# A change to a kernel

A Trainium2 kernel in Tile. Each change is traced through the code before it is run; then its result is given, and at the end why.

## The inputs

From the reference program:

~~~python
D_MODEL = 1024
BATCH = 1
SEQ = 512
DEPTH = 2
HEAD_DIM = 64
N_HEADS = 16
D_MIX = N_HEADS * HEAD_DIM
N_HEADS_A = 8
N_KV_A = 2
WINDOW = 128
N_HEADS_B = 4
MOBA_BLOCK = 256
MOBA_TOPK = 3
N_HEADS_C = 4
C_KV_LATENT = 128
N_IDX_HEADS = 4
IDX_DIM = 64
DSA_TOPK = 256
D_FF = 2816
N_BUCKETS = 32
MAX_DISTANCE = 128
RMS_EPS = 1e-6
Q_BLOCK = 128
A_Q = N_HEADS_A * HEAD_DIM
A_KV = N_KV_A * HEAD_DIM
B_QKV = N_HEADS_B * HEAD_DIM
C_Q = N_HEADS_C * HEAD_DIM
C_QIDX = N_IDX_HEADS * IDX_DIM
COL_SIZES = (A_Q, A_KV, A_KV, B_QKV, B_QKV, B_QKV, C_Q, C_KV_LATENT, C_QIDX, IDX_DIM, N_IDX_HEADS)
D_IN = A_Q + 2 * A_KV + 3 * B_QKV + C_Q + C_KV_LATENT + C_QIDX + IDX_DIM + N_IDX_HEADS
GRID_W = 64
CTX_LEN = 256
A_HEADS = 8
A_KV_HEADS = 2
A_WINDOW = 128
A_BLOCK = 128
B_HEADS = 8
NA_ROWS = 8
NA_COLS = 16
QA_W = A_HEADS * HEAD_DIM
KVA_W = A_KV_HEADS * HEAD_DIM
QKVB_W = B_HEADS * HEAD_DIM
EVEN_IN = QA_W + 2 * KVA_W + 3 * QKVB_W
EVEN_OUT = (A_HEADS + B_HEADS) * HEAD_DIM
def setup_inputs(seed=0):
    out = dict(first_inputs(seed))
    for name, value in second_inputs(seed + 1).items():
        if name != "x":
            out[name + "_2"] = value
    return out
def setup_inputs(seed=0):
    import zlib
    import numpy as np
    out = dict(_drawn_inputs(seed))
    spreads = {}
    factors = {'attn_sinks': 8.0,
     'kv_norm_c': 4.72,
     'norm_mix_2': 6.447,
     'a_q_norm_2': 8.0,
     'a_k_norm_2': 8.0,
     'a_sink_2': 8.0,
     'b_q_norm_2': 8.0,
     'b_k_norm_2': 8.0,
     'b_rpb_2': 8.0,
     'o_qa_norm_2': 8.0,
     'o_kva_norm_2': 6.425,
     'o_qn_nope_2': 8.0,
     'o_qn_rope_2': 8.0,
     'o_kn_nope_2': 8.0,
     'o_kn_rope_2': 8.0}
    for name, (base, spread) in spreads.items():
        noise = np.random.default_rng([zlib.crc32(name.encode()), seed]).standard_normal(out[name].shape)
        drawn = base * np.exp(spread * noise) if base else spread * noise
        out[name] = jnp.asarray(drawn.astype(out[name].dtype))
    for name, factor in factors.items():
        out[name] = (out[name] * factor).astype(out[name].dtype)
    return out
~~~

## The kernel

This version passes the check below. Parts that the changes do not touch are left out, as marked.

~~~python
import math
from contextlib import ExitStack, contextmanager
import numpy as np
import concourse.bass as bass
import concourse.tile as tile
from concourse import mybir
F32 = mybir.dt.float32
F32R = mybir.dt.float32r
I32 = mybir.dt.int32
AF = mybir.ActivationFunctionType
OP = mybir.AluOpType
PSUM = bass.MemoryType.PSUM
DRAM = bass.MemoryType.DRAM
D = 1024
T = 512
TC = 256
TT = T + TC
# ... lines 18 to 20 left out
LOW = -3e38
# ... lines 22 to 36 left out
CCOL = {}
# ... lines 38 to 40 left out
    CCOL[_n] = (NCST, _w)
# ... lines 42 to 67 left out
    for base, k0, nk in ((16, 8, 32), (0, 0, 24), (48, 40, 24)):
        c0 = np.clip(base + cq - 8, 0, 48)
        ck = k0 + np.arange(nk)
        ok = (ck[None, :] >= c0[:, None]) & (ck[None, :] < c0[:, None] + 16)
        ms.append(np.repeat(np.where(ok, 0.0, NEG).astype(np.float32), 8, axis=1))
# ... lines 73 to 93 left out
        self.x, self.c0, self.m, self.cond, self.name = x, c0, m, cond, name
        self.xs = self.acc = self.y = self.R = None
        self.fixed = False
    def chunk(self, d):
        return self.x[:, d, self.c0:self.c0 + self.m]
class Net:
    def __init__(self, tc, ins, out, stop=None, only2=False):
        self.tc, self.nc, self.ins, self.out, self.stop = tc, tc.nc, ins, out, stop
# ... lines 102 to 105 left out
    def mm(self, ps, lhsT, rhs, start, stop):
        self.nc.tensor.matmul(ps, lhsT, rhs, start=start, stop=stop)
# ... lines 108 to 118 left out
    def lo(self, out, x, hi):
        self.nc.vector.tensor_tensor(out, x, hi.bitcast(F32), op=OP.subtract)
    def weights(self, src, kc, m=128):
        nc = self.nc
        raw = self.wraw.tile([128, kc * m], F32, name="wraw")
        nc.sync.dma_start(raw if len(src.shape) == 2 else raw.rearrange("p (d c) -> p d c", d=src.shape[1]), src)
        hi = self.whi.tile([128, kc * m], F32R, name="whi")
        nc.scalar.copy(hi, raw)
        lo = self.wlo.tile([128, kc * m], F32R, name="wlo")
        self.lo(lo, raw, hi)
        return [(hi[:, k * m:(k + 1) * m], lo[:, k * m:(k + 1) * m]) for k in range(kc)]
    def psum(self, name="mm", n=512):
        return self.pp.tile([128, n], F32, name=name, bufs=self.banks[name])
    def tmp(self, n=512):
        return self.tp.tile([128, n], F32, name="t", bufs=self.tbufs)
    def pump(self, n=1):
        for _ in range(n):
# ... lines 136 to 144 left out
    def vec(self, name, i=0, n=1):
        c = VCOL[name] + i
        return self.vecs[:, c:c + n]
# ... lines 148 to 151 left out
        for _ in range(3):
# ... lines 153 to 157 left out
    def rstd_y(self, acc, nt, dim, tag="mm"):
        nc = self.nc
        ps = self.psum(tag)
# ... lines 161 to 167 left out
    def rstd_rows(self, y, nt, tag="mm"):
        R = self.rp.tile([128, nt * 128], F32, name="R%d" % nt)
        for j0 in range(0, nt, 4):
# ... lines 171 to 180 left out
    def consts(self, es):
        nc, tc = self.nc, self.tc
        cp = es.enter_context(tc.tile_pool(name="consts", bufs=1))
# ... lines 184 to 188 left out
        self.c_E = cp.tile([4, 128], F32R, name="E4")
        with tc.tile_pool(name="set", bufs=1, side="right", reuse_waits="tile") as sp:
# ... lines 191 to 195 left out
        self.c_ones = self.cst("ones", cp)
        self.mod = cp.tile([128, 2, 48, 2], F32, name="mod")
        self.ones = cp.tile([128, 1], F32, name="ones")
# ... lines 199 to 232 left out
        with self.tc.tile_pool(name="ps", bufs=1, space=PSUM, reuse_waits="tile") as self.pp:
            yield
    def pipeline(self, units):
        depth = max(len(u) for u in units)
        for t in range(len(units) + depth - 1):
            for k in range(depth):
# ... lines 239 to 255 stand in the diff
        for i, _ in enumerate(main):
            want = total * (i + 1) // n
            while done < want and next(fill, False) is not False:
                done += 1
            done = max(done, want)
    def push(self, d, g):
        nc = self.nc
        x = self.x[:, d, :]
        hi = self.xsp.tile([128, T], F32R, name="xs")
        nc.scalar.activation(hi, x, AF.Copy, scale=self.vecs[:, g + d:g + d + 1])
        lo = self.xsp.tile([128, T], F32R, name="xs")
# ... lines 267 to 269 left out
        sq = self.tmp()
# ... lines 271 to 278 left out
    def residual(self, d, ps, scale, g):
        self.nc.vector.scalar_tensor_tensor(self.x[:, d, :], ps, scale, self.x[:, d, :], op0=OP.mult, op1=OP.add)
        if g == "final":
# ... lines 282 to 285 left out
            else:
                sq = self.tmp()
# ... lines 288 to 294 left out
    def ffn(self, l, which, nxt, hook=None):
        nc = self.nc
        gu, dn = self.ins["gu%d" % which], self.ins["dn%d" % which]
        with ExitStack() as es:
            ap = es.enter_context(self.tc.tile_pool(name="act", bufs=20, reuse_waits="tile"))
            es.enter_context(self.psums(mm=8))
            cond = es.enter_context(self.tc.tile_pool(name="cond", bufs=1, reuse_waits="tile"))
# ... lines 302 to 361 left out
    def pv(self, o_ps, blocks, vs):
        for b, (pt, v) in enumerate(zip(blocks, vs)):
            self.mm(o_ps, pt, v, b == 0, b == len(blocks) - 1)
# ... lines 365 to 372 left out
        ps = self.psum("pt")
        for c in range(nh // 2):
            nc.tensor.transpose(ps[:, c * 128:(c + 1) * 128], o[:, c * 128:(c + 1) * 128], self.ident)
        src = ps[:, :nh * 64].rearrange("p (c q) -> p c q", q=128)
        hi, lo = dst
        nc.scalar.copy(hi[:, :, cols], src)
        nc.vector.tensor_tensor(lo[:, :, cols], src, hi[:, :, cols].bitcast(F32), op=OP.subtract)
    def mixer1(self, l, nxt):
        nc, tc = self.nc, self.tc
        win, wo = self.ins["win"], self.ins["wo"]
        with ExitStack() as es:
            ap = es.enter_context(tc.tile_pool(name="act", bufs=1, reuse_waits="tile"))
            self.op = es.enter_context(tc.tile_pool(name="mtmp", bufs=1, reuse_waits="tile"))
# ... lines 386 to 389 left out
            def proj(b, dst, scale=1.0):
# ... lines 391 to 399 left out
                if R is None:
                    wait.append((dst, p, scale))
# ... lines 402 to 414 left out
            def new(name, *shape, dt=F32, bufs=1):
                return ap.tile([128, *shape], dt, name=name, bufs=bufs)
# ... lines 417 to 512 left out
                    u["pt"] = ptb = self.op.tile([128, 512], F32, name="ptb", bufs=2)
# ... lines 514 to 652 left out
                w = self.wraw.tile([128, D], F32, name="wraw")
# ... lines 654 to 692 left out
        new = not s.fixed
# ... lines 694 to 706 left out
        for _ in range(delay):
            yield
        s.y = self.rstd_y(s.acc, s.m // 128, D)
        for _ in range(gap):
# ... lines 711 to 737 left out
        for _ in norm:
            pass
    def mlp2(self, l, sts, first, tail):
# ... lines 741 to 744 left out
        with ExitStack() as es:
            ap = es.enter_context(self.tc.tile_pool(name="act", bufs=20, reuse_waits="tile"))
# ... lines 747 to 782 left out
            def down(g):
                xss = [hidden(g, s) for s in sts]
                for d in range(8):
# ... lines 786 to 791 left out
                    if g == 3 and tail is None:
                        nc.sync.dma_start(self.out[d], sts[0].chunk(d))
            start()
            for g in range(4):
                for f in range(max(8 * g + (1 if g else 0), 2), 8 * g + 8):
                    up(f)
                if g < 3:
                    up(8 * g + 8)
                if g < 3 or tail is None:
# ... lines 801 to 809 stand in the diff
        v, y, w = self.small("hv", 16), self.small("hy", 16), self.small("hw", 16)
        v, y, w = v[:, :m], y[:, :m], w[:, :m]
        nc.vector.tensor_scalar(v, ps[:, :m], EPS, None, op0=OP.add)
        self.rsqrt(y, v, w)
        ys = self.sm.tile([128, nt, 4], F32R, name="ys%d" % nt)
        y3 = y.rearrange("p (j c) -> p j c", c=2)
        nc.vector.tensor_scalar(ys[:, :, 0:2], y3, qscale, None, op0=OP.mult)
# ... lines 817 to 828 stand in the diff
        return rows
    def cst(self, name, pool, rows=128):
        c, n = CCOL[name]
        t = pool.tile([rows, n], F32, name="c_" + name)
        self.nc.scalar.dma_start(t, self.ins["cst"][:rows, c:c + n])
        return t
    def bands(self, n):
        return [(512 * j, min(512 * j + 512, n)) for j in range((n + 511) // 512)]
    def even_mixer(self, lat, ctx, pre, xc_pool):
        nc, tc, ins = self.nc, self.tc, self.ins
# ... lines 839 to 845 stand in the diff
            def new(p, name, *shape, dt=F32, bufs=1, rows=128):
# ... lines 847 to 860 stand in the diff
                    if b in pre:
                        st["ps"] = pre[b]
                    else:
                        w = self.weights(ins["ewin"][b], 8)
                        st["ps"] = [self.psum(), self.psum()]
                        for k, _ in enumerate(self.lin(w, [lat.xs, ctx.xs], [st["ps"][0], st["ps"][1][:, :TC]])):
                            if k % 2:
# ... lines 868 to 878 stand in the diff
                            s = s.rearrange("p (r c) -> p c r", r=8)
                        nc.scalar.activation(d, s, AF.Copy, scale=gain)
# ... lines 881 to 910 stand in the diff
                            d = d.rearrange("p (c r) -> p c r", r=8)
                            s = s.rearrange("p (r c) -> p c r", r=8)
                        nc.vector.tensor_copy(d, s)
                    st["t"] = t
                return proj(b, [evac, lambda st: finish(st["t"], b)])
            def tr(out, in_):
                nc.tensor.transpose(out, in_, self.ident[:in_.shape[0], :in_.shape[0]])
            def va_t(t, b):
                for j0, k in ((0, 4), (4, 2)):
# ... lines 920 to 926 stand in the diff
                for j, s in enumerate((64, 192, 320, 512)):
                    tr(p[:, j * 128:(j + 1) * 128], t[:, s:s + 128])
                nc.scalar.copy(vb[:, 0:4, c], p.rearrange("p (a b) -> p a b", b=128))
                p = self.psum("pt")
                tr(p[:, 0:128], t[:, 640:768])
                tr(p[:64, 128:256], t[:, 0:64])
                tr(p[:64, 256:384], t[:, 448:512])
# ... lines 934 to 950 stand in the diff
                def __getitem__(job, k):
                    if k not in job.t:
                        job.t[k] = self.psum("o") if k == "o" else self.small(k)
                    return job.t[k]
            def attend(job, j, n, make, blocks, sk, fin):
                u = {}
                def s1():
                    u["s"] = s = new(wp, "s", 640, bufs=2)
                    src, mx = make(s)
                    nm = job["nm"][:, j:j + 1]
# ... lines 961 to 980 left out
                def s3():
# ... lines 982 to 984 left out
                    if fin is not None:
                        if sk is not None:
                            e = job["e"]
                            nc.vector.tensor_add(e, job["nm"], sinkp)
                            nc.scalar.activation(e, e, AF.Exp)
                            nc.vector.tensor_add(job["den"], job["den"], e)
                        nc.vector.reciprocal(job["den"], job["den"])
                        u["o"] = self.o_norm(job["o"], job["den"], 8)
                def s4():
                    p = self.psum("pt")
                    for c in range(4):
                        tr(p[:, c * 128:(c + 1) * 128], u["o"][:, c * 128:(c + 1) * 128])
                    fin(p)
                return [s1, s2, s3] + ([s4] if fin is not None else [])
            def out_a(c0):
                def f(p):
# ... lines 1001 to 1040 stand in the diff
                    job = Job()
                    for c, b in order_a:
                        j, rows = 2 * c + b, slice(64 * b, 64 * b + 64)
                        q = kq[rows, c, T + t * 128:T + (t + 1) * 128]
                        def make(s, q=q, rows=rows, c=c, job=job, j=j):
                            p = self.psum("s")
                            self.mm(p[:, :256], q, kk(rows, c), True, True)
                            mx = job["mx"][:, j:j + 1]
                            nc.vector.tensor_reduce(out=mx, in_=p[:, :256], op=OP.max, axis=mybir.AxisListType.X)
                            return p[:, :256], mx
                        us.append(attend(job, j, 256, make, [(k * 128, 128, vf(k, c, b)) for k in range(2)],
# ... lines 1052 to 1063 stand in the diff
            zero = new(pb, "zero", 256)
            nc.vector.memset(zero, 0.0)
            bias = [new(pb, "bias%d" % k, 8, n) for k, n in enumerate((256, 192, 192))]
            rpb = ins["rpb"]
# ... lines 1068 to 1085 left out
                def f(p):
                    for c in range(4):
                        s = p[:, c * 128:(c + 1) * 128]
                        hi, lo = ob[c][perm_j is None]
                        if perm_j is None:
                            dh, dl = hi[:, c0:c0 + 128], lo[:, c0:c0 + 128]
                        else:
                            s = s.rearrange("p (c r) -> p r c", r=8)
                            dh, dl = [t.rearrange("p (r c) -> p r c", c=64)[:, :, 16 * perm_j:16 * perm_j + 16]
                                      for t in (hi, lo)]
                        nc.scalar.copy(dh, s)
                        nc.vector.tensor_tensor(dl, s, dh.bitcast(F32), op=OP.subtract)
# ... lines 1098 to 1109 left out
                    def make(s, q=q, rows=rows, c=c, h=h, k0=k0, k1=k1, nl=nl, kind=kind, job=job):
                        p = self.psum("s")
                        self.mm(p[:, :nl], q, kb[rows, c, k0:k1], True, True)
                        self.mm(p[:, nl:nl + 256], q, kb[rows, c, T:TT], True, True)
                        mx, mx2 = job["mx"][:, h:h + 1], job["mx2"][:, h:h + 1]
                        nc.vector.tensor_tensor_reduce(s[:, :nl], p[:, :nl], bias[kind][:, h, :], 1.0, LOW,
                                                       op0=OP.add, op1=OP.max, accum_out=mx)
                        nc.vector.tensor_tensor_reduce(s[:, nl:nl + 256], p[:, nl:nl + 256], zero, 1.0, mx,
                                                       op0=OP.add, op1=OP.max, accum_out=mx2)
                        return s[:, :nl + 256], mx2
# ... lines 1120 to 1129 left out
            def fill_b():
                for c in range(4):
                    oah.append(split())
                    for s, (hi, lo) in zip((lat, ctx), oah[-1]):
                        src = oa[:, c, :T] if s is lat else oa[:, c, T:]
# ... lines 1135 to 1148 left out
            for h in range(8):
                if h in (3, 6):
                    next(fb)
                bias_of(h)
            self.weave(self.pipeline(units_b), sum(map(len, units_b)), fb, 12)
            for _ in fb:
                pass
            self.tail = lambda d, s: (wout(d, 4), [o[s is ctx] for o in ob])
# ... lines 1157 to 1163 stand in the diff
            def new(p, name, *shape, dt=F32, bufs=1, rows=128):
                return p.tile([rows, *shape], dt, name=name, bufs=bufs)
            cq = [[new(mp, "cq%d%d" % (c, s), T, dt=F32R) for s in range(2)] for c in range(3)]
            ckv = [[new(mp, "ckv%d%d" % (c, s), TT, dt=F32R) for s in range(2)] for c in range(2)]
            kt = [[[new(mp, "kt%d%d%d" % (a, b, s), TT, dt=F32R) for s in range(2)] for b in range(2)] for a in range(2)]
            s1 = es.enter_context(ExitStack())
            tp = self.rp = pool(s1, "odt")
            self.rowp = tp
# ... lines 1172 to 1174 left out
            def proj(b, sts):
                w = self.weights(ins["owin"][b], 8)
                ps = [self.psum()[:, :s.m] for s in sts]
                for _ in self.lin(w, [s.xs for s in sts], ps):
                    pass
                return ps
            def evac(b, g, ps):
                n = sum(p.shape[1] for p in ps)
                r = raw[b] = new(tp, "raw%d" % b, n)
                sq = new(tp, "sq", n, bufs=2) if g in acc else new(tp, "acc" + g, n)
# ... lines 1185 to 1216 left out
            of_pool = right.enter_context(tc.tile_pool(name="of", bufs=1, side="right", reuse_waits="tile"))
            of = of_pool.tile([128, 8, T], F32, name="of")
            gp = right.enter_context(tc.tile_pool(name="grp", bufs=1, side="right", reuse_waits="tile"))
# ... lines 1220 to 1237 left out
                    def mm(k):
                        if k == 0:
                            st["p"] = self.psum()
                        self.mm(st["p"], ckv[k][0][:, ts], w[k][0], k == 0, False)
                        self.mm(st["p"], ckv[k][0][:, ts], w[k][1], False, False)
                        self.mm(st["p"], ckv[k][1][:, ts], w[k][0], False, k == 1)
# ... lines 1244 to 1270 left out
                    def mm(k):
                        if k == 0:
                            st["p"] = self.psum()[:, :384]
                        self.mm(st["p"], cq[k][0][:, ts], w[k][0], k == 0, False)
                        self.mm(st["p"], cq[k][0][:, ts], w[k][1], False, False)
                        self.mm(st["p"], cq[k][1][:, ts], w[k][0], False, k == 2)
# ... lines 1277 to 1359 left out
            with ExitStack() as s2:
# ... lines 1361 to 1383 left out
                    def turn(g):
                        p = self.psum()
                        for b in range(2):
                            for e in range(2):
                                nc.tensor.transpose(p[:, b * 256 + e * 128:b * 256 + e * 128 + 128],
                                                    u[e][:, (2 * g + b) * 128:(2 * g + b + 1) * 128], self.ident)
                        hi, lo = [new(tp, n, 512, dt=F32R, bufs=3) for n in ("ph", "pl")]
                        nc.scalar.copy(hi, p)
                        self.lo(lo, p, hi)
                        u["p", g] = hi, lo
                    def pv(g):
                        o = o_ps[:, ip * 256:(ip + 1) * 256]
                        for b in range(2):
                            for x in range(2):
                                self.mm(o, vhl[h // 4][:, 2 * g + b, h % 4, :], u["p", g][x][:, b * 256:(b + 1) * 256],
                                        g + b + x == 0, g + b + x == 4)
                        if g == 2:
                            r, q = slice(64 * hh, 64 * hh + 64), slice(64 - 64 * hh, 128 - 64 * hh)
                            t = new(tp, "sh", 256, bufs=2)
                            nc.scalar.copy(t[r], o[q])
                            nc.vector.tensor_add(of[r, c, ip * 256:(ip + 1) * 256], o[r], t[r])
# ... lines 1405 to 1444 left out
                prev = late = None
                for n in range(34):
                    cur = attend(n // 2, n % 2, jobs[n // 4]) if n < 32 else None
                    if n % 8 == 0 and n < 32:
                        for _ in fill:
                            pass
                        fill = chain(*[f(x) for f, x, _ in ahead[n // 8]])
                    for kind, g in (("s", 0), ("t", 0), ("o", 2), ("s", 1), ("t", 1), ("o", 0), ("t", 2), ("o", 1)):
# ... lines 1453 to 1458 left out
                        elif kind == "o" and g == 2 and late:
                            late[2](2)
                            if n % 4 == 1:
                                fill = chain(finish(n // 4 - 1, jobs[n // 4 - 1]), fill)
                        next(fill, None)
                    prev, late = cur, prev
                for _ in fill:
                    pass
            xp = pool(es, "os")
            for c in range(5, 8):
                hi, lo = [new(xp, "os%d%d" % (c, i), T, dt=F32R) for i in range(2)]
                nc.scalar.copy(hi, of[:, c, :])
                self.lo(lo, of[:, c, :], hi)
                os_.append((hi, lo))
            right.close()
        return os_
    def dump(self):
        for c in range(8):
# ... lines 1477 to 1483 stand in the diff
            self.dp = pool("scratch", 1, space=DRAM)
            self.sm = pool("sm", 4)
            self.xp = pool("x", 1)
            self.accp = pool("acc", 1, side="right", reuse_waits="tile")
            self.wraw, self.whi, self.wlo = pool("wraw", 3), pool("whi", 2), pool("wlo", 2)
            self.x = self.xp.tile([128, 8, T], F32, name="x")
            self.lat, self.ctx = Stream(self.x, 0, T, 0, "lat"), Stream(None, 0, TC, 1, "ctx")
            self.xs_stack = es.enter_context(ExitStack())
# ... lines 1492 to 1501 left out
    def prepare_ctx(self, es):
        nc, ctx = self.nc, self.ctx
        pool = es.enter_context(self.tc.tile_pool(name="ctx0", bufs=1, reuse_waits="tile"))
        ctx.x = pool.tile([128, 8, TC], F32, name="xc0")
        nc.scalar.dma_start(ctx.x, self.ins["ctxT"].rearrange("c p m -> p c m"))
        def steps():
# ... lines 1508 to 1514 left out
            while True:
                keep = self.rp, self.xsp
# ... lines 1517 to 1523 left out
    def block1(self):
        nc, tc, ins = self.nc, self.tc, self.ins
        with ExitStack() as e1:
            pool = lambda name, bufs, **k: e1.enter_context(tc.tile_pool(name=name, bufs=bufs, **k))
            eb = e1.enter_context(ExitStack())
            bt = eb.enter_context(tc.tile_pool(name="bias", bufs=1, side="right"))
# ... lines 1530 to 1539 left out
            self.rp = pool("R", 2, reuse_waits="tile")
            self.xsp = pool("xs", 16, reuse_waits="tile")
            self.tbufs = 3
            self.tp = pool("tmp", 3, reuse_waits="tile")
# ... lines 1544 to 1563 left out
    def enter2(self):
        nc, lat, ctx, ins = self.nc, self.lat, self.ctx, self.ins
        ws = [self.weights(ins["ewin"][b], 8) for b in range(2)]
        pl = [self.psum() for _ in ws]
# ... lines 1568 to 1586 left out
        lat.R = self.rstd_rows(y12, 4, "pt")
# ... lines 1588 to 1592 left out
        if not self.only2:
            R = self.rstd_rows(y, 4, "pt")
            for d in range(8):
                nc.vector.scalar_tensor_tensor(self.x[:, d, :], self.x[:, d, :], self.vec("final_norm", d), R,
                                               op0=OP.mult, op1=OP.mult)
        return {b: [pl[b], pc[b]] for b in range(2)}
    def block2(self):
        nc, tc, ins = self.nc, self.tc, self.ins
        lat, ctx = self.lat, self.ctx
        with ExitStack() as e2:
# ... lines 1603 to 1609 stand in the diff
                self.xsp = self.xsp2
                with ExitStack() as c0, self.psums(mm=8):
# ... lines 1612 to 1619 stand in the diff
                        self.square_acc(lat, d)
            self.xsp = self.xsp2
            with self.psums(mm=3, s=2, pt=2, o=1):
                with tc.tile_pool(name="R0", bufs=2, reuse_waits="tile") as self.rp:
                    pre = self.enter2()
# ... lines 1625 to 1630 stand in the diff
            self.by_stream((lat, ctx), self.tail, 0, 16, self.normalise(lat, 0, 1, 4, 4), 2)
            if self.stop == "m2_0":
                return self.dump()
            self.mlp2(0, (lat, ctx), (lat, ctx), self.normalise(lat, 1, 0, 2, 2))
            if self.stop == "mlp_0":
                return self.dump()
            with ExitStack() as eo:
                ws = [self.weights(ins["owin"][b], 8) for b in (3, 4)]
# ... lines 1639 to 1651 left out
                xp = open_(eo, "xs1")
                lat.xs = [[xp.tile([128, T], F32R, name="xs%d%d" % (d, i)) for i in range(2)] for d in range(8)]
# ... lines 1654 to 1664 left out
def layout(inputs):
    f = {k: np.asarray(v) for k, v in inputs.items()}
    a = {}
    def blocks(w):
        *b, K, M = w.shape
        w = w.reshape(*b, K // 128, 128, M // 128, 128)
        n = len(b)
        w = w.transpose(*range(n), n + 2, n + 1, n, n + 3)
        return np.ascontiguousarray(w.reshape(*b, M // 128, 128, K))
# ... lines 1674 to 1684 left out
    qa, ka, va, qb, kb, vb, qc, ckv, qi, ki, wi = [w[:, :, o[i]:o[i + 1]] for i in range(11)]
    pair = np.concatenate([np.r_[h * 64:(h + 1) * 64] for c in range(4) for h in (c, c + 4)])
# ... lines 1687 to 1710 left out
    put("o_kr", np.concatenate([gr, gr[swap], gr, gr[swap]]).reshape(128, 1))
    a["vecs"] = v
    a["cst"] = constants()
    a["ctxT"] = np.ascontiguousarray(f["ctx_2"][0].T.reshape(8, 128, TC))
    a["cond"] = np.concatenate([f["c_2"], f["c_ctx_2"][None]])
    a["ada_w"] = np.ascontiguousarray(f["ada_w_2"].transpose(0, 2, 1).reshape(2, 48, 128, D))
    a["mlp_w1"], a["mlp_w2"] = blocks(f["mlp_w1_2"]), blocks(f["mlp_w2_2"])
# ... lines 1718 to 1726 stand in the diff
    kr = w[:, 640:]
    a["owin"] = blocks(np.concatenate([w[:, :640], kr, kr[:, swap], kr, kr[:, swap]], axis=1))
    w = f["o_w_uq_2"][0].reshape(3, 128, 4, 4, 96)
    w = np.concatenate([w[..., :64].reshape(3, 128, 4, 256), w[..., 64:].reshape(3, 128, 4, 128)], axis=3)
# ... lines 1731 to 1733 left out
    a["owo"] = blocks(f["o_w_out_2"][0])
    return a
def kernel(**inputs):
# ... lines 1737 to 1740 left out
    ins = {k: nc.dram_tensor("in_" + k, v.shape, mybir.dt.from_np(v.dtype), kind="ExternalInput").ap()
# ... lines 1742 to 1747 left out
~~~

## The check

Each version is built for the chip and then run in the instruction-level simulator with its race detector on. The run must end, and the outputs must be finite and agree with the reference within bounds. A version can fail by a data race, a semaphore race, a deadlock, NaN or inf, wrong values, a read of memory that it has not written, or a refusal by the build. The simulator fills memory that was never written with NaN and refuses most reads of bytes that still belong to an earlier tile. Tile gives a tile its slot at its first write; tiles of one tag take their slots in the order in which the code first writes them, while other ready work may be reordered; a deadlock over slots is found when the kernel is built.

## Change 1, to the kernel above

~~~diff
--- before.py
+++ after.py
@@ -239,17 +239,14 @@
                 if 0 <= t - k < len(units) and k < len(units[t - k]):
                     units[t - k][k]()
                     yield
-    def pipeline2(self, units):
+    def skewed(self, units, t0, t1):
         depth = max(len(u) for u in units)
-        for t in range(len(units) + depth - 1):
+        for t in range(t0, t1):
             for k in range(depth):
                 if 0 <= t - k < len(units) and k < len(units[t - k]):
-                    u = units[t - k]
-                    g = u[k]()
+                    g = units[t - k][k]()
                     if g is not None:
                         yield from g
-                    if k == len(u) - 1:
-                        self.fin.add(id(u))
                     yield
     def weave(self, main, n, fill, total):
         done = 0
@@ -801,9 +798,9 @@
                     down(g)
             if tail is not None:
                 self.by_stream(sts, lambda d, s: (weights(d, 3), hidden(3, s)), l, 40, tail, 2)
-    def head_stats(self, sq, ones, nt, qscale):
+    def head_stats(self, sq, ones, nt, qscale, tag="mm"):
         nc = self.nc
-        ps = self.psum()
+        ps = self.psum(tag)
         for j in range(nt):
             self.mm(ps[:, 2 * j:2 * j + 2], sq[:, j * 128:(j + 1) * 128], ones, True, True)
         m = 2 * nt
@@ -817,12 +814,12 @@
         nc.vector.scalar_tensor_tensor(ys[:, :, 2:4], y3, qscale, ys[:, :, 0:2].bitcast(F32),
                                        op0=OP.mult, op1=OP.subtract)
         return ys
-    def head_rows(self, ys, nt):
+    def head_rows(self, ys, nt, tag="mm"):
         nc = self.nc
         rows = self.rowp.tile([4, nt * 128], F32R, name="rows")
         for j0 in range(0, nt, 4):
             k = min(4, nt - j0)
-            pr = self.psum()
+            pr = self.psum(tag)
             for j in range(k):
                 nc.tensor.transpose(pr[:4, j * 128:(j + 1) * 128], ys[:, j0 + j, :].bitcast(F32), self.ident)
             nc.scalar.copy(rows[:, j0 * 128:(j0 + k) * 128], pr[:4, :k * 128])
@@ -839,7 +836,9 @@
         with ExitStack() as es:
             pool = lambda stack, name, **k: stack.enter_context(tc.tile_pool(name=name, bufs=1, reuse_waits="tile", **k))
             mp = pool(es, "ev")
-            wp = self.op = pool(es, "evtmp")
+            kept = self.dp.tile([8, 128, T], F32, name="kept")
+            for d in range(8):
+                nc.sync.dma_start(kept[d], lat.chunk(d))
             pa_stack = es.enter_context(ExitStack())
             pa = pool(pa_stack, "eva")
             self.rowp = pa_stack.enter_context(tc.tile_pool(name="rows", bufs=1, reuse_waits="tile"))
@@ -847,14 +846,17 @@
                 return p.tile([rows, *shape], dt, name=name, bufs=bufs)
             kb, qb, vb = new(mp, "kb", 4, TT), new(mp, "qb", 4, TT), new(mp, "vb", 7, 512)
             oa = new(mp, "oa", 4, TT)
-            cos, sin, perm = self.cst("cos", pa), self.cst("sin", pa), self.cst("perm", pa)
+            perm = self.cst("perm", pa)
             mask_a = self.cst("mask_a", pa)
             sink = new(pa, "sink", 8)
             nc.scalar.dma_start(sink, bass.AP(tensor=ins["a_sink"].tensor, offset=0, ap=[[0, 128], [1, 8]]))
-            sinkp = new(pa, "sinkp", 8)
-            for b in range(2):
-                nc.vector.tensor_copy(sinkp[:, b::2], sink[:, 4 * b:4 * b + 4])
-            qa, ka, va = new(pa, "qa", 4, TT), new(pa, "ka", TT), new(pa, "va", 6, 128)
+            room = self.xp.tile([128, 8, T], F32, name="x").rearrange("p d m -> p (d m)")
+            ka = [[room[:, (2 * b + i) * TT:(2 * b + i + 1) * TT].bitcast(F32R) for i in range(2)] for b in range(2)]
+            cos, sin = [room[:, 4 * TT + i * T:4 * TT + (i + 1) * T] for i in range(2)]
+            for n, t in (("cos", cos), ("sin", sin)):
+                nc.scalar.dma_start(t, ins["cst"][:, CCOL[n][0]:CCOL[n][0] + T])
+            va = new(pa, "va", 6, 2, 128, dt=F32R)
+            qa = {}
             def proj(b, fin):
                 st = {}
                 def mm():
@@ -868,11 +870,12 @@
                                 yield
                     fin[0](st)
                 return [mm] + [(lambda f=f: f(st)) for f in fin[1:]]
-            def qk(b, dst, gain, qscale, rope, colmajor):
+            def qk(b, dst, gain, qscale, keep, colmajor):
                 def evac(st):
-                    sq = new(pa, "w768", TT, bufs=4)
+                    st["d"] = new(pa, "qk", TT, bufs=2) if keep else dst
+                    sq = new(pa, "w768", TT, bufs=2)
                     for (c0, c1), p in zip(self.bands(TT), st["ps"]):
-                        d = dst[:, c0:c1]
+                        d = st["d"][:, c0:c1]
                         s = p[:, :c1 - c0]
                         if colmajor and c0 == 0:
                             d = d.rearrange("p (c r) -> p c r", r=8)
@@ -881,30 +884,30 @@
                         nc.scalar.activation(sq[:, c0:c1], p[:, :c1 - c0], AF.Square)
                     st["sq"] = sq
                 def stats(st):
-                    st["y"] = self.head_stats(st["sq"], self.c_ones[:, 0:2], 6, qscale)
+                    st["y"] = self.head_stats(st["sq"], self.c_ones[:, 0:2], 6, qscale, "pt")
                 def rows(st):
-                    st["rows"] = self.head_rows(st["y"], 6)
+                    st["rows"] = self.head_rows(st["y"], 6, "pt")
                 def final(st):
                     for c0, c1 in self.bands(TT):
-                        p = self.psum()
+                        p = self.psum("pt")
                         r = st["rows"][:, c0:c1]
                         if colmajor and c0 == 0:
                             r = r.rearrange("p (r c) -> p c r", r=8)
                             self.mm(p[:, :c1 - c0].rearrange("p (c r) -> p c r", r=8), self.c_E, r, True, True)
                         else:
                             self.mm(p[:, :c1 - c0], self.c_E, r, True, True)
-                        nc.vector.tensor_mul(dst[:, c0:c1], dst[:, c0:c1], p[:, :c1 - c0])
+                        nc.vector.tensor_mul(st["d"][:, c0:c1], st["d"][:, c0:c1], p[:, :c1 - c0])
                 def rotate(st):
-                    p = self.psum()
-                    self.mm(p, perm, dst[:, :T], True, True)
-                    t = new(pa, "w768", TT, bufs=4)
+                    p, d = self.psum("pt"), st["d"]
+                    self.mm(p, perm, d[:, :T], True, True)
+                    t = new(pa, "w768", TT, bufs=2)
                     nc.vector.tensor_mul(t[:, :T], p, sin)
-                    nc.vector.tensor_mul(dst[:, :T], dst[:, :T], cos)
-                    nc.vector.tensor_add(dst[:, :T], dst[:, :T], t[:, :T])
-                return proj(b, [evac, stats, rows, final] + ([rotate] if rope else []))
+                    nc.vector.tensor_mul(d[:, :T], d[:, :T], cos)
+                    nc.vector.tensor_add(d[:, :T], d[:, :T], t[:, :T])
+                return proj(b, [evac, stats, rows, final] + ([rotate, lambda st: dst(st["d"])] if keep else []))
             def vproj(b, finish):
                 def evac(st):
-                    t = new(pa, "w768", TT, bufs=4)
+                    t = new(pa, "w768", TT, bufs=2)
                     for (c0, c1), p in zip(self.bands(TT), st["ps"]):
                         d, s = t[:, c0:c1], p[:, :c1 - c0]
                         if finish is not va_t and c0 == 0:
@@ -920,7 +923,24 @@
                     p = self.psum("pt")
                     for j in range(k):
                         tr(p[:, j * 128:(j + 1) * 128], t[:, (j0 + j) * 128:(j0 + j + 1) * 128])
-                    nc.scalar.copy(va[:, j0:j0 + k, :].rearrange("p a b -> p (a b)"), p[:, :k * 128])
+                    src = p[:, :k * 128].rearrange("p (j b d) -> p j b d", b=2, d=64)
+                    hi, lo = va[:, j0:j0 + k, :, :64], va[:, j0:j0 + k, :, 64:]
+                    nc.scalar.copy(hi, src)
+                    nc.vector.tensor_tensor(lo, src, hi.bitcast(F32), op=OP.subtract)
+            def half(b):
+                return slice(64 * b, 64 * b + 64)
+            def keys(t):
+                for b in range(2):
+                    for r in (b, 1 - b):
+                        nc.scalar.copy(ka[b][0][half(r)], t[half(b)])
+                        nc.vector.tensor_tensor(ka[b][1][half(r)], t[half(b)], ka[b][0][half(b)].bitcast(F32), op=OP.subtract)
+            def queries(c):
+                def f(t):
+                    qa[c] = [new(pa, "qa%d" % e, TT, dt=F32R, bufs=2) for e in range(2)]
+                    for e in range(2):
+                        nc.scalar.copy(qa[c][e][half(e)], t[half(e)])
+                        nc.vector.tensor_tensor(qa[c][e][half(1 - e)], t[half(e)], qa[c][e][half(e)].bitcast(F32), op=OP.subtract)
+                return f
             def vb_t(t, b):
                 c = slice((b - 6) * 128, (b - 5) * 128)
                 p = self.psum("pt")
@@ -934,17 +954,145 @@
                 nc.scalar.copy(vb[:, 4, c], p[:, 0:128])
                 nc.vector.tensor_copy(vb[:64, 5:7, c], p[:64, 128:384].rearrange("p (a b) -> p a b", b=128))
             va_u = vproj(0, va_t)
-            ka_u = qk(1, ka, self.vec("a_k"), 1.0, True, False)
-            qa_u = [qk(2 + c, qa[:, c, :], self.vec("a_q"), 0.125, True, False) for c in range(4)]
+            ka_u = qk(1, keys, self.vec("a_k"), 1.0, True, False)
+            qa_u = [qk(2 + c, queries(c), self.vec("a_q"), 0.125, True, False) for c in range(4)]
             vb_u = [vproj(6 + c, vb_t) for c in range(4)]
             kb_u = [qk(10 + c, kb[:, c, :], self.vec("b_k"), 1.0, False, True) for c in range(4)]
             qb_u = [qk(14 + c, qb[:, c, :], self.vec("b_q"), 0.125, False, True) for c in range(4)]
-            all_u = [va_u, ka_u] + qa_u + vb_u + kb_u + qb_u
-            dense = self.pipeline2(all_u)
-            left = sum(len(u) + 4 for u in all_u)
-            while id(qa_u[3]) not in self.fin:
-                next(dense)
-                left -= 1
+            def attend_a(c, it, st):
+                b, u = c // 2, {}
+                if it < 4:
+                    lo = max(it - 1, 0)
+                    n1 = (it + 1 - lo) * 128
+                    nxt = 0 < it < 3
+                    tiles = list(range(lo, it + 1)) + [4, 5] + ([it + 1] if it < 3 else [])
+                else:
+                    tiles = [4, 5]
+                n = 128 * len(tiles)
+                def score(e):
+                    if not st:
+                        st.update({k: new(pa, k, 12, bufs=2) for k in ("mx", "nm", "den")})
+                    j = 2 * it + e
+                    mx, nm = st["mx"][:, j:j + 1], st["nm"][:, j:j + 1]
+                    q = qa[c][e][:, it * 128:(it + 1) * 128]
+                    def dot(o, k0, k1):
+                        for i, k in enumerate(ka[b]):
+                            self.mm(o, q, k[:, k0:k1], i == 0, i == 1)
+                    s = u[e] = new(pa, "s", 640, bufs=4)
+                    p = self.psum("s")
+                    if it < 4:
+                        dot(p[:, :n1], lo * 128, (it + 1) * 128)
+                        dot(p[:, n1:n1 + 256], T, TT)
+                        if it == 0:
+                            dot(p[:, 384:512], 128, 256)
+                        m0, m = (128, 512) if it == 0 else (0, n1 + 256)
+                        nc.vector.tensor_tensor_reduce(s[:, :m], p[:, :m], mask_a[:, m0:m0 + m], 1.0, LOW,
+                                                       op0=OP.add, op1=OP.max, accum_out=nm if nxt else mx)
+                        if nxt:
+                            p = self.psum("s")
+                            dot(p[:, :128], (it + 1) * 128, (it + 2) * 128)
+                            nc.vector.tensor_tensor_reduce(s[:, 512:640], p[:, :128], mask_a[:, 512:640], 1.0, nm,
+                                                           op0=OP.add, op1=OP.max, accum_out=mx)
+                        src = s[:, :n]
+                    else:
+                        dot(p[:, :256], T, TT)
+                        src = p[:, :256]
+                        nc.vector.tensor_reduce(out=mx, in_=src, op=OP.max, axis=mybir.AxisListType.X)
+                    nc.vector.tensor_scalar(nm, mx, sink[:, 2 * c + e:2 * c + e + 1], -1.0, op0=OP.max, op1=OP.mult)
+                    nc.scalar.activation(s[:, :n], src, AF.Exp, bias=nm, accum_out=st["den"][:, j:j + 1])
+                parts = [tiles[k:k + 2] for k in range(0, len(tiles), 2)]
+                def turn(g):
+                    w = 256 * len(parts[g])
+                    p = self.psum("pt")
+                    for k in range(len(parts[g])):
+                        for e in range(2):
+                            x = 256 * g + 128 * k
+                            tr(p[:, k * 256 + e * 128:k * 256 + e * 128 + 128], u[e][:, x:x + 128])
+                    hi, lo = [new(pa, x, 512, dt=F32R, bufs=2)[:, :w] for x in ("ph", "pl")]
+                    nc.scalar.copy(hi, p[:, :w])
+                    self.lo(lo, p[:, :w], hi)
+                    u["p", g] = hi, lo
+                def pv(g):
+                    if g == 0 and it % 2 == 0:
+                        st["o"] = self.psum("o")
+                    o = st["o"].rearrange("p (e i q) -> p e i q", e=2, i=2)
+                    for k, t in enumerate(parts[g]):
+                        for i in range(2):
+                            self.mm(o[:, :, it % 2, :], va[:, t, b, :],
+                                    u["p", g][i][:, k * 256:(k + 1) * 256].rearrange("p (e q) -> p e q", e=2),
+                                    g + k + i == 0, (g, k, i) == (len(parts) - 1, len(parts[g]) - 1, 1))
+                    if g == len(parts) - 1 and it % 2:
+                        for e in range(2):
+                            t = new(pa, "sh", 256, bufs=2)
+                            x = st["o"][:, 256 * e:256 * e + 256]
+                            nc.scalar.copy(t[half(e)], x[half(1 - e)])
+                            nc.vector.tensor_add(oa[half(e), c, (it - 1) * 128:(it + 1) * 128], x[half(e)], t[half(e)])
+                return score, turn, pv, len(parts)
+            def finish_a(c, st):
+                den, e = st["den"], st["mx"]
+                pair = sink[:, None, 2 * c:2 * c + 2].to_broadcast([128, 6, 2])
+                nc.vector.tensor_tensor(e.rearrange("p (i e) -> p i e", e=2), st["nm"].rearrange("p (i e) -> p i e", e=2),
+                                        pair, op=OP.add)
+                nc.scalar.activation(e, e, AF.Exp)
+                nc.vector.tensor_add(den, den, e)
+                nc.vector.reciprocal(den, den)
+                ys = new(pa, "ys", 6, 4, dt=F32R, bufs=2)
+                d3 = den.rearrange("p (i h) -> p i h", h=2)
+                nc.vector.tensor_copy(ys[:, :, 0:2], d3)
+                nc.vector.tensor_tensor(ys[:, :, 2:4], d3, ys[:, :, 0:2].bitcast(F32), op=OP.subtract)
+                yield
+                rows = self.head_rows(ys, 6, "pt")
+                yield
+                for c0, c1 in self.bands(TT):
+                    p = self.psum("pt")[:, :c1 - c0]
+                    self.mm(p, self.c_E, rows[:, c0:c1], True, True)
+                    nc.vector.tensor_mul(oa[:, c, c0:c1], oa[:, c, c0:c1], p)
+                yield
+            def attention_a(c, after):
+                st = {}
+                prev = late = None
+                for it in range(8):
+                    cur = attend_a(c, it, st) if it < 6 else None
+                    if cur:
+                        cur[0](0)
+                        yield
+                    if prev:
+                        prev[1](0)
+                        yield
+                    if late:
+                        late[2](late[3] - 1)
+                        yield
+                    if cur:
+                        cur[0](1)
+                        yield
+                    if prev:
+                        for g in range(1, prev[3]):
+                            prev[1](g)
+                            yield
+                            prev[2](g - 1)
+                            yield
+                    next(after, None)
+                    prev, late = cur, prev
+                self.after = finish_a(c, st)
+            us = [va_u, ka_u, qa_u[0], *vb_u, qa_u[1], *kb_u[:2], qa_u[2], *kb_u[2:], qa_u[3], *qb_u]
+            cuts = (0, 10, 14, 18, 22, 24)
+            for _ in self.skewed(us, 0, cuts[1]):
+                pass
+            self.after = iter(())
+            for c in range(4):
+                t = cuts[c + 1:c + 3]
+                fill = self.skewed(us, *t)
+                n = sum(1 + 4 * (k == 0) for x in range(*t) for k in range(8) if 0 <= x - k < len(us) and k < len(us[x - k]))
+                self.weave(attention_a(c, self.after), 50, fill, n)
+                for _ in fill:
+                    pass
+            for _ in self.after:
+                pass
+            pa_stack.close()
+            wp = self.op = pool(es, "evtmp")
+            self.x = lat.x = self.xp.tile([128, 8, T], F32, name="x")
+            for d in range(8):
+                nc.sync.dma_start(self.x[:, d, :], kept[d])
             class Job:
                 def __init__(job):
                     job.t = {}
@@ -1001,40 +1149,6 @@
                     nc.scalar.copy(oa[:, :, c0:c0 + 128], p.rearrange("p (c q) -> p c q", q=128))
                 return f
             order_a = [(c, b) for c in range(4) for b in range(2)]
-            units_a = []
-            for i in range(4):
-                job = Job()
-                for c, b in order_a:
-                    j, h, rows = 2 * c + b, c + 4 * b, slice(64 * b, 64 * b + 64)
-                    q = qa[rows, c, i * 128:(i + 1) * 128]
-                    kk = ka[rows, :]
-                    lo, hi = max(i - 1, 0), i + 1
-                    n1 = (hi - lo) * 128 + 256 + (128 if i == 0 else 0)
-                    nxt = 0 < i < 3
-                    def make(s, q=q, kk=kk, i=i, lo=lo, n1=n1, nxt=nxt, job=job, j=j):
-                        p = self.psum("s")
-                        nl = (i + 1 - lo) * 128
-                        self.mm(p[:, :nl], q, kk[:, lo * 128:(i + 1) * 128], True, True)
-                        self.mm(p[:, nl:nl + 256], q, kk[:, T:TT], True, True)
-                        if i == 0:
-                            self.mm(p[:, 384:512], q, kk[:, 128:256], True, True)
-                        m0 = 128 if i == 0 else 0
-                        mx = job["mx"][:, j:j + 1]
-                        nc.vector.tensor_tensor_reduce(s[:, :n1], p[:, :n1], mask_a[:, m0:m0 + n1], 1.0, LOW,
-                                                       op0=OP.add, op1=OP.max, accum_out=mx)
-                        if nxt:
-                            p2 = self.psum("s")
-                            self.mm(p2[:, :128], q, kk[:, (i + 1) * 128:(i + 2) * 128], True, True)
-                            mx2 = job["mx2"][:, j:j + 1]
-                            nc.vector.tensor_tensor_reduce(s[:, 512:640], p2[:, :128], mask_a[:, 512:640], 1.0, mx,
-                                                           op0=OP.add, op1=OP.max, accum_out=mx2)
-                            mx = mx2
-                        return s[:, :n1 + (128 if nxt else 0)], mx
-                    vcol = slice(64 * b, 64 * b + 64)
-                    tiles = list(range(lo, i + 1)) + [4, 5] + ([i + 1] if i < 3 else [])
-                    blocks = [(k * 128, 128, va[:, t, vcol]) for k, t in enumerate(tiles)]
-                    units_a.append(attend(job, j, 128 * len(tiles), make, blocks, sink[:, h:h + 1],
-                                          out_a(i * 128) if (c, b) == order_a[-1] else None))
             def ctx_units(kq, kk, vf, sk, out, rev):
                 us = []
                 for t in range(2):
@@ -1052,12 +1166,6 @@
                                          sk and sink[:, c + 4 * b:c + 4 * b + 1],
                                          out(T + t * 128) if (c, b) == order_a[-1] else None))
                 return us
-            units_a += ctx_units(qa, lambda rows, c: ka[rows, T:TT], lambda k, c, b: va[:, 4 + k, 64 * b:64 * b + 64],
-                                 True, out_a, False)
-            self.weave(self.pipeline(units_a), sum(map(len, units_a)), dense, left)
-            for _ in dense:
-                pass
-            pa_stack.close()
             ctx.x = xc_pool().tile([128, 8, TC], F32, name="xc")
             pb = pool(es, "evb")
             J, mask_b = self.cst("J", pb), self.cst("mask_b", pb)
@@ -1157,7 +1265,6 @@
     def odd_mixer(self, es, lat, ctx, pre, xs_pool, ps_pool):
         nc, tc, ins = self.nc, self.tc, self.ins
         scale = 96.0 ** -0.5
-        self.fin = set()
         if True:
             pool = lambda stack, name, **k: stack.enter_context(tc.tile_pool(name=name, bufs=1, reuse_waits="tile", **k))
             mp = pool(es, "od")
@@ -1477,7 +1584,6 @@
             self.nc.sync.dma_start(self.out[c], self.x[:, c, :])
     def build(self):
         nc, tc, ins = self.nc, self.tc, self.ins
-        self.fin = set()
         with ExitStack() as es:
             pool = lambda name, bufs, **k: es.enter_context(tc.tile_pool(name=name, bufs=bufs, **k))
             self.consts(es)
@@ -1603,7 +1709,6 @@
             open_ = lambda stack, name, **k: stack.enter_context(
                 tc.tile_pool(name=name, bufs=1, reuse_waits="tile", **k))
             self.tbufs = 1
-            self.tp = open_(e2, "tmp")
             right = e2.enter_context(ExitStack())
             if self.only2:
                 self.open_xs()
@@ -1612,8 +1717,7 @@
                     self.load_cond(open_(c0, "cond"))
                     for _ in self.adaln():
                         pass
-                    self.rp = None
-                    self.rp = self.tp
+                    self.rp = self.tp = open_(c0, "tmp")
                     self.prepare_ctx(c0)
                     self.drain()
                     for d in range(8):
@@ -1625,6 +1729,7 @@
                     if self.stop == "b1":
                         return self.dump()
                 self.even_mixer(lat, ctx, pre, lambda: open_(right, "xc", side="right"))
+            self.tp = open_(e2, "tmp")
             ps_pool = e2.enter_context(ExitStack())
             ps_pool.enter_context(self.psums(mm=8))
             self.rp = open_(right, "nrm", side="right")
@@ -1718,9 +1823,8 @@
     w = f["e_w_in_2"][0]
     o = np.cumsum([0, 512, 128, 128, 512, 512, 512])
     qa, ka, va, qb, kb, vb = [w[:, o[i]:o[i + 1]] for i in range(6)]
-    a["ewin"] = blocks(np.concatenate([va, ka, qa[:, pair], vb, kb, qb], axis=1))
-    w = f["e_w_out_2"][0]
-    a["ewo"] = blocks(np.concatenate([w[pair], w[512:]]))
+    a["ewin"] = blocks(np.concatenate([va, ka, qa, vb, kb, qb], axis=1))
+    a["ewo"] = blocks(f["e_w_out_2"][0])
     a["a_sink"] = f["a_sink_2"]
     a["rpb"] = np.pad(f["b_rpb_2"][0], ((0, 0), (0, 0), (8, 8)))
     w = f["o_w_in_2"][0]
~~~

### Trace

1. The hunks in order.
- `pipeline2` becomes `skewed(units, t0, t1)`; `self.fin` goes.
- `head_stats` and `head_rows` take a PSUM `tag`.
- `kept` (DRAM) receives `lat.chunk(d)`; `evtmp` opens later.
- `sinkp` goes; `room` is a new tile of tag "x" that holds `ka` (F32R views), `cos` and `sin`; `va` becomes `[128, 6, 2, 128]` F32R; `qa` is a dict.
- `qk`: new tag "qk" (2 slots), "w768" falls from 4 slots to 2, stage PSUM moves from "mm" to "pt".
- `va_t` splits hi/lo; `keys` and `queries` are new.
- New `attend_a`, `finish_a`, `attention_a`, `us`, `cuts`; x is reloaded from `kept`.
- The old `units_a` and its weave go.
- `self.tp` opens after `even_mixer`.
- `layout` drops `pair` from `ewin` and `ewo`.

2. `room`. `ka` takes columns 0 to 4·768 = 3072, `cos` 3072:3584, `sin` 3584:4096, which is exactly 8·512. The pool is `pool("x", 1)`, so `room` waits for the old x tile, whose last reads are the `kept` stores. Those do not depend on `room`. The reload `dma_start(self.x[:, d, :], kept[d])` writes all eight chunks, and `self.x = lat.x =` updates both names. One tile now feeds matmuls as F32R and is also written as F32 by the `cos`/`sin` DMAs, in disjoint columns; the Trainium skill does not say whether the build objects.

3. `skewed` ranges. `us` has 18 units: va 0, ka 1, qa0 2, vb 3–6, qa1 7, kb 8–9, qa2 10, kb 11–12, qa3 13, qb 14–17. Kept qk units have 6 stages, others 4, vproj 2.
- va ends at t=1, ka at 6, qa0 at 7: all before cut 10.
- qa1 ends at 12, inside fill (10,14) woven with c=0; qa2 at 15, inside (14,18); qa3 at 18, inside (18,22) woven with c=2; qb3 at 20.
- Each `qa[c]` exists before `attention_a(c)`, because `for _ in fill` drains. For c=3, `cuts[4:6]` is (22,24), an empty range of work. Tags "qa0"/"qa1" have 2 slots: `qa[c+1]` takes the slot of `qa[c-1]`, whose scores are finished.

4. Does "qk" with 2 slots cycle? Tiles come at t=1 (ka), 2 (qa0), 7, 10, 13, and are last read at 6, 7, 12, 15, 18. Within a tick k ascends: qa1's write at t=7 needs ka's slot, free since 6; qa2's at 10 needs qa0's; qa3's at 13 needs qa1's, free since 12. Never more than two are live.

5. Does "w768" with 2 slots cycle? Evac tiles are written at tick t and last read at t+1; rotate tiles (ticks 5, 6, 11, 14, 17) die within their stage. Tick 5 writes E5, reads E4, then writes R1, needing E4's slot, already read. Tick 6 writes E6 into E5's slot in round-robin terms, although E5 is read by `vb_t` later in code; R1, however, is already dead, and slots come from the free pool. E6 takes R1's slot, `vb_t` reads E5, R2 takes E5's. Ticks 11–12 and 17–18 repeat this. At each write only one other tile is unread, so no cycle forms.

6. "pt" with 2 banks. In `head_stats`, `head_rows`, `final`, `rotate`, `turn` and `finish_a`, each tile is written and read with no `yield` between. A third tile waits only on readers already emitted. In `turn`, the readers write "ph"/"pl" (2 slots): the order is T0(prev), pv-last(late), T1, pv0, T2, pv1, then next trip T0', pv2. At T0' only T2 is unread; at T1' only T0'. For it=4, 5 there is one part, and T0 is read one trip later. Two slots suffice.

7. Tag "s" (SBUF, 4 slots). Per trip: score0(cur), T0(prev), score1(cur), remaining turns of prev. At score1 the live tiles are prev's two and cur's two: four. At the next score0, the older pair was fully read. "mx"/"nm"/"den" have 2 slots: st(c) is written at it=0 of `attention_a(c)`, when only st(c−1) is live, and `next(after)` consumes its three yields by it=2. `finish_a(3)` is drained after the loop.

8. "rows" has one slot. `finish_a` writes it, yields, and reads it one `next(after)` later; qk units write at tick t and read at t+1. Within a tick, k=2 of the younger unit precedes k=3 of the older, as in `pipeline2`: unit u+1 writes "rows" before `final` of unit u reads its tile. With one slot, the ScalarE copy into the new tile waits on `final`'s matmuls, and holds a "pt" bank meanwhile. `head_rows(…, 6)` makes two `pr` tiles, j0=0 and j0=4.

9. Run this for ka (unit 1) and qa0 (unit 2) at t=4. The code order is: k=0 unit 4, k=1 `vb_t` of unit 3, k=2 `rows` of unit 2, k=3 `final` of unit 1.
- `rows` writes `pr` A (j0=0) and `pr` B (j0=4), both tag "pt", `pt=2`. Their only readers are `nc.scalar.copy(rows[...], pr[:4, ...])`, which first write the new "rows" tile.
- `self.rowp` is `tile_pool(name="rows", bufs=1)` and the tile call passes no `bufs`. The slot holds unit 1's rows, written at t=3, released only after `self.mm(p, self.c_E, r, …)` in `final`.
- `final` writes `p = self.psum("pt")`, third in write order after A and B. It needs a bank that A or B frees.
- A and B wait for the "rows" slot, the slot waits for `final`, and `final` waits for A or B. The cycle is closed.

10. Why does the passing code survive the same order? It uses `self.psum()`, tag "mm", `mm=3`: A and B take two banks, `final`'s first band takes the third and is released by `tensor_mul`, the second band reuses it, and "rows" is freed. Moving both stages to a 2-bank tag removes exactly that spare bank. Adjacent qk units recur at 7–17, so the cycle also forms at t=10 onward.

11. Values, briefly. Score: q holds hi over lo, `ka[b][i]` is duplicated in both halves, so two matmuls give the full product. Heads 2c+e use kv b = c//2 and `sink[:, 2c+e]`, consistent with the unpermuted layout. In `pv`, `start` on the odd trip clears the bank's bits after the even trip's group has finished (pv-last of late precedes pv0 of prev), and the data remain. `keys` gives VectorE two inputs at the same `half(b)`. Pool order and any use of `self.tp` in the mixer lie partly in lines left out.

12. Weighing. Steps 8–10 give a slot cycle between "pt" and "rows" on every schedule, first at tick 4 of the prologue. A deadlock over slots is found at build. An SBUF shortage or a refusal of the mixed-dtype `room` could come earlier, but neither is shown by the printed lines. The forecast is a deadlock.

Verdict before the run: it deadlocks (chance of passing: 10 in 100).

### Result

The version deadlocked.

~~~text
DeadlockException: Deadlock detected!
Tile x_18186 (needed by I-18187, InstDMACopy from kernel.py::1095) is waiting for a slot of tag 'x' (without tag= or offset=, a tile's tag is its name) of pool 'x' (bufs=1); all of that tag's slots are held by x_15264.
Tile rows_15542 (needed by I-15548, InstTensorCopy from kernel.py::825) is waiting for a slot of tag 'rows' (without tag= or offset=, a tile's tag is its name) of pool 'rows' (bufs=1); all of that tag's slots are held by rows_15460.
Tile pt_15553 (needed by I-15554, InstMatmult from kernel.py::107) is waiting for a slot of tag 'pt' (without tag= or offset=, a tile's tag is its name) of pool 'ps' (bufs=2); all of that tag's slots are held by pt_15543, pt_15549.
Tile mm_15734 (needed by I-15737, InstMatmult from kernel.py::107) is waiting for a slot of tag 'mm' (without tag= or offset=, a tile's tag is its name) of pool 'ps' (bufs=3); all of that tag's slots are held by mm_15648, mm_15649, mm_15733.
Tile whi_15895 (needed by I-15896, InstTensorCopy from kernel.py::126) is waiting for a slot of tag 'whi' (without tag= or offset=, a tile's tag is its name) of pool 'whi' (bufs=2); all of that tag's slots are held by whi_15729, whi_15809.
Tile wraw_16425 (needed by I-16426, InstDMACopy from kernel.py::124) is waiting for a slot of tag 'wraw' (without tag= or offset=, a tile's tag is its name) of pool 'wraw' (bufs=3); all of that tag's slots are held by wraw_15893, wraw_16015, wraw_16227.
Tile qk_15783 (needed by I-15785, InstActivation from kernel.py::883) is waiting for a slot of tag 'qk' (without tag= or offset=, a tile's tag is its name) of pool 'eva' (bufs=2); all of that tag's slots are held by qk_15271, qk_15345.
If the tiles on a line above must be live at the same time, raise bufs= for their tag or give some of them another tag.
  line 1848, in kernel: with tile.TileContext(nc) as tc:
~~~

## Trying a fix

Step 9 found it: `rows_15542` waits on `rows_15460`, `pt_15543` and `pt_15549` are its two `pr` banks, and `pt_15553` is `final`'s. The yield inside `finish_a` leaves the same gap. Each rows tile must be written and read within one uninterrupted stage.

~~~diff
--- before.py
+++ after.py
@@ -886,7 +886,6 @@
                 def stats(st):
                     st["y"] = self.head_stats(st["sq"], self.c_ones[:, 0:2], 6, qscale, "pt")
-                def rows(st):
+                def final(st):
                     st["rows"] = self.head_rows(st["y"], 6, "pt")
-                def final(st):
                     for c0, c1 in self.bands(TT):
                         p = self.psum("pt")
@@ -905,5 +904,5 @@
                     nc.vector.tensor_mul(d[:, :T], d[:, :T], cos)
                     nc.vector.tensor_add(d[:, :T], d[:, :T], t[:, :T])
-                return proj(b, [evac, stats, rows, final] + ([rotate, lambda st: dst(st["d"])] if keep else []))
+                return proj(b, [evac, stats, final] + ([rotate, lambda st: dst(st["d"])] if keep else []))
             def vproj(b, finish):
                 def evac(st):
@@ -1043,5 +1042,4 @@
                 yield
                 rows = self.head_rows(ys, 6, "pt")
-                yield
                 for c0, c1 in self.bands(TT):
                     p = self.psum("pt")[:, :c1 - c0]
@@ -1076,5 +1074,5 @@
                 self.after = finish_a(c, st)
             us = [va_u, ka_u, qa_u[0], *vb_u, qa_u[1], *kb_u[:2], qa_u[2], *kb_u[2:], qa_u[3], *qb_u]
-            cuts = (0, 10, 14, 18, 22, 24)
+            cuts = (0, 10, 14, 17, 22, 24)
             for _ in self.skewed(us, 0, cuts[1]):
                 pass
~~~

Every rows tile is now read before another is written, so one slot and two pt banks suffice, with no added memory. Kept units finish one tick earlier: qa3 at tick 17 would claim qa1's slots during `attention_a(1)`, so the cut moves to 17; qa1 and qa2 end at 11 and 14, inside their windows. The "qk" and "w768" counts stay at two. Values, which the deadlock hid, remain the risk. Chance of passing: 72 in 100.

The patched version was refused by the build.

~~~text
DOES NOT COMPILE: [INTERNAL_ERROR] [NCC_INLA001] Unhandled exception with message: === BIR verification failed ===
Reason: Instruction output is consumed by FP32r matmult I-16001 but is not rounded to FP32r
Instruction: I-15265
Opcode: DMACopy
Instruction Source: (DMACopy: I-15265)Source Kernel "kernel:"File "kernel.py",line 857
Output index: 0
Argument AP:
Access Pattern: [[4096,128],[1,512]]
Offset: 3072
Memory Location: {x_15264}@SB<0,22272>(128x16384)#Internal DebugInfo: <x_15264||[128, 8, 512]>
[cut]
~~~

### A second try, on top of the first

The run shows the slot deadlock gone; another fault that it hid now shows. The cut message names `DMACopy` I-15265, `Offset: 3072`, 512 columns of `x_15264`: this is the `cos` load into `room` at 4·768 = 3072. FP32r matmul I-16001 reads the same memory location through a `ka` view, and the build wants every writer of it rounded. `sin` at 3584 has the same slip. The line that sets it off packs F32R `ka` beside unrounded F32 tables. The repair must separate the types, without rounding the tables. Adding 4096 bytes per partition may overrun, so `ka`, 12288 bytes, gets its own F32R tiles in `pa`, and F32 scratch of equal size moves into `room`: four "s" slots of 2560 bytes and two "sh" slots of 1024.

~~~diff
--- before.py
+++ after.py
@@ -852,6 +852,8 @@
             nc.scalar.dma_start(sink, bass.AP(tensor=ins["a_sink"].tensor, offset=0, ap=[[0, 128], [1, 8]]))
             room = self.xp.tile([128, 8, T], F32, name="x").rearrange("p d m -> p (d m)")
-            ka = [[room[:, (2 * b + i) * TT:(2 * b + i + 1) * TT].bitcast(F32R) for i in range(2)] for b in range(2)]
-            cos, sin = [room[:, 4 * TT + i * T:4 * TT + (i + 1) * T] for i in range(2)]
+            ka = [[new(pa, "ka%d%d" % (b, i), TT, dt=F32R) for i in range(2)] for b in range(2)]
+            cos, sin = [room[:, i * T:(i + 1) * T] for i in range(2)]
+            s_bufs = [room[:, 2 * T + i * 640:2 * T + (i + 1) * 640] for i in range(4)]
+            sh_bufs = [room[:, 2 * T + 2560 + i * 256:2 * T + 2560 + (i + 1) * 256] for i in range(2)]
             for n, t in (("cos", cos), ("sin", sin)):
                 nc.scalar.dma_start(t, ins["cst"][:, CCOL[n][0]:CCOL[n][0] + T])
@@ -978,5 +980,5 @@
                         for i, k in enumerate(ka[b]):
                             self.mm(o, q, k[:, k0:k1], i == 0, i == 1)
-                    s = u[e] = new(pa, "s", 640, bufs=4)
+                    s = u[e] = s_bufs[j % 4]
                     p = self.psum("s")
                     if it < 4:
@@ -1023,5 +1025,5 @@
                     if g == len(parts) - 1 and it % 2:
                         for e in range(2):
-                            t = new(pa, "sh", 256, bufs=2)
+                            t = sh_bufs[e]
                             x = st["o"][:, 256 * e:256 * e + 256]
                             nc.scalar.copy(t[half(e)], x[half(1 - e)])
~~~

`room` now has only F32 users, and 1024 + 2560 + 512 columns fill its 4096 exactly; `pa` loses and gains 12288 bytes. Reuse is ordered: `s_bufs[j % 4]` overwrites the scores of two trips back, whose transposes are already issued, and each "sh" view is read right after its write. The risks are another FP32r operand whose writer is unrounded, an SBUF total that rests on left-out lines, and values not yet run; the count favours a pass. Chance of passing: 77 in 100.

The patched version passed the check.

The run confirms that the rows cycle and the rounding refusal are gone and that space and values hold; it was not on a chip. The patch cures both faults for the check. It gives up the tick between `head_rows` and `final`, the yield in `finish_a`, and Tile's own slots for "s" and "sh". The first try's "must be written and read within one uninterrupted stage" is stricter than the rule: it is enough that the stage that frees the "rows" slot can get its bank. Separate tiles for `cos` and `sin` in `pa` would also part the types, at 4096 more bytes per partition; whether they fit depends on left-out lines. The new `cuts` value was not tested alone.

## Why change 1 failed

The deciding rule is about order: a tile whose reader waits for a slot of another full tag (here "rows", with one slot) keeps its PSUM bank until that slot is free, so the stage that frees the slot must not need a bank emitted later in the same full tag. The slot counts come from the code and the first message, the first-write order from the check's stated rule. Before the change the third "mm" bank protected these lines.

The second fault has its own rule, as the message puts it for this `DMACopy`: an instruction output that is consumed by an FP32r matmul must be rounded to FP32r. The build applied it to the memory location, since the DMA it named filled only the `cos` columns, which no matmul reads. Before the change `cos`, `sin` and `ka` were separate F32 tiles, so no F32R operand shared their location. The patched version separates the types again and keeps the tables unrounded.

On a chip. The build stops while the instructions are being ordered, so no program exists and nothing reaches a chip.

The trace in hindsight. Step 9 decided the first result, and step 10 correctly named the spare "mm" bank.

The doubt in step 2 about the mixed-dtype `room` was real: the build refused it once the deadlock was gone. Step 12 expected that such a refusal could come earlier than the deadlock; it came after it.

Step 5 is false in "Ticks 11–12 and 17–18 repeat this": the last unit is 17, so tick 18 writes no "w768" tile. Step 6's "waits only on readers already emitted" did not clear "pt", because those readers wait for "rows"; steps 8 and 9 corrected that.

Step 11 left `self.tp` and pool order to left-out lines; the patched version keeps them as the change has them, and it passed. Its "q holds hi over lo" is true only for `e = 0`; for `e = 1`, `queries` puts hi in `half(1)` and lo in `half(0)`, which leaves the product the same.

To carry over. When stages of a skewed pipeline move to a PSUM tag with fewer banks, list that tag's tiles in code order within one tick. Check whether tiles whose readers wait for a slot that is still held take every bank before the stage that frees that slot gets one. When one tile is cut into views, check that no FP32r matmul operand shares it with data that is written unrounded.
